# A change to a kernel

A Trainium2 kernel in raw Bass. Each change is traced through the code before it is run; then its result is given, and at the end why.

## The inputs

From the reference program:

~~~python
D_MODEL = 2048
BATCH = 1
SEQ = 512
DEPTH = 1
DEC_BATCH = 8
DEC_SEQ = 1
PAST_LEN = 2048
PAGE_SIZE = 128
N_HEADS = 16
N_KV_HEADS = 2
HEAD_DIM = 64
GROUP = N_HEADS // N_KV_HEADS
ATTN_WIDTH = N_HEADS * HEAD_DIM
KV_WIDTH = N_KV_HEADS * HEAD_DIM
WINDOW = 128
BLOCK = WINDOW
ROPE_THETA = 10000.0
CONV_WIDTH = D_MODEL // 2
CONV_K = 3
D_FF = 5632
PLE_DIM = 256
RMS_EPS = 1e-6
IN_COLS = ATTN_WIDTH + 2 * KV_WIDTH + 3 * CONV_WIDTH + 2 * D_MODEL
kernel_name = "hybrid_swa_sink_shortconv_convffn_step"
_drawn_inputs = setup_inputs
def setup_inputs(seed: int = 0) -> dict:
    key = jax.random.key(seed)
    ks = jax.random.split(key, 26)
    f32 = jnp.float32
    def nrm(k, shape, scale=1.0):
        return jax.random.normal(k, shape, f32) * scale
    def gain(k):
        return 1.0 + 0.05 * jax.random.normal(k, (DEPTH, D_MODEL), f32)
    return {
        "x_prompt": nrm(ks[0], (BATCH, SEQ, D_MODEL)),
        "x_sample": nrm(ks[1], (DEC_BATCH, DEC_SEQ, D_MODEL)),
        "state_attn_k": nrm(ks[2], (DEPTH, DEC_BATCH, WINDOW, N_KV_HEADS, HEAD_DIM)),
        "state_attn_v": nrm(ks[3], (DEPTH, DEC_BATCH, WINDOW, N_KV_HEADS, HEAD_DIM)),
        "state_conv": nrm(ks[4], (DEPTH, DEC_BATCH, CONV_K - 1, CONV_WIDTH)),
        "state_ffn_conv": nrm(ks[5], (DEPTH, DEC_BATCH, CONV_K - 1, D_FF)),
        "p_prompt": nrm(ks[6], (DEPTH, BATCH, SEQ, PLE_DIM)),
        "p_sample": nrm(ks[7], (DEPTH, DEC_BATCH, DEC_SEQ, PLE_DIM)),
        "norm_mix_pre": gain(ks[8]),
        "norm_mix_post": gain(ks[9]),
        "norm_ffn_pre": gain(ks[10]),
        "norm_ffn_post": gain(ks[11]),
        "w_in": nrm(ks[12], (DEPTH, D_MODEL, IN_COLS), D_MODEL ** -0.5),
        "attn_sinks": nrm(ks[13], (DEPTH, N_HEADS), 0.5),
        "conv_w": nrm(ks[14], (DEPTH, CONV_K, CONV_WIDTH), CONV_K ** -0.5),
        "w_attn_branch": nrm(ks[15], (DEPTH, ATTN_WIDTH, D_MODEL), ATTN_WIDTH ** -0.5),
        "w_conv_branch": nrm(ks[16], (DEPTH, CONV_WIDTH, D_MODEL), CONV_WIDTH ** -0.5),
        "b_gate": nrm(ks[17], (DEPTH, 2, D_MODEL), 0.02),
        "w_o": nrm(ks[18], (DEPTH, D_MODEL, D_MODEL), D_MODEL ** -0.5),
        "w_ffn_up": nrm(ks[19], (DEPTH, D_MODEL, 2 * D_FF), D_MODEL ** -0.5),
        "ffn_conv_w": nrm(ks[20], (DEPTH, CONV_K, D_FF), CONV_K ** -0.5),
        "ffn_conv_b": nrm(ks[21], (DEPTH, D_FF), 0.02),
        "w_ffn_down": nrm(ks[22], (DEPTH, D_FF, D_MODEL), D_FF ** -0.5),
        "w_ple": nrm(ks[23], (DEPTH, PLE_DIM, D_MODEL), PLE_DIM ** -0.5),
        "w_ple_gate": nrm(ks[24], (DEPTH, D_MODEL, D_MODEL), D_MODEL ** -0.5),
    }
def setup_inputs(seed=0):
    import zlib
    import numpy as np
    out = dict(_drawn_inputs(seed))
    spreads = {}
    factors = {'attn_sinks': 8.0, 'b_gate': 8.0, 'ffn_conv_b': 5.062}
    for name, (base, spread) in spreads.items():
        noise = np.random.default_rng([zlib.crc32(name.encode()), seed]).standard_normal(out[name].shape)
        drawn = base * np.exp(spread * noise) if base else spread * noise
        out[name] = __import__('jax').numpy.asarray(drawn.astype(out[name].dtype))
    for name, factor in factors.items():
        out[name] = (out[name] * factor).astype(out[name].dtype)
    return out
~~~

## The kernel

This version passes the check below. Parts that the changes do not touch are left out, as marked.

~~~python
from contextlib import ExitStack
import concourse.bass as bass
from concourse import mybir
import numpy as np
P = 128
D = 2048
KD = D // P
TP, TS = 512, 8
T = TP + TS
HALF = T // 2
HD, NH, NKV, GRP = 64, 16, 2, 8
KA = NH * HD // P
# ... lines 13 to 18 left out
EPS = 1e-6
# ... lines 20 to 54 left out
C_MIXPRE, C_MIXPOST, C_FFNPRE, C_FFNPOST = 0, KD, 2 * KD, 3 * KD
C_CONVW = 4 * KD
C_BGATE = C_CONVW + 3 * KA
C_FCONVW = C_BGATE + 2 * KD
C_FCONVB = C_FCONVW + 3 * KF
NCHAN = C_FCONVB + KF
def build(nc, sstream, x_in, p_in, chan_in, sinkp_in, sinks_in, cstate_in, fstate_in,
# ... lines 62 to 65 left out
    with ExitStack() as ctx:
# ... lines 67 to 72 left out
        def at(name, shape, offset, dt=f32):
# ... lines 74 to 82 left out
        def sub(name, shape, dt=f32):
            t_ = at(name, shape, o[0], dt)
            o[0] += -(-int(np.prod(shape[1:])) // 8) * 32
            return t_
# ... lines 87 to 138 left out
        SR = 3 * 32 + GRP
# ... lines 140 to 159 left out
        y_sb = at("y_sb", [P, KD, T], r_g)
# ... lines 161 to 163 left out
        ge = sub("ge", [P, T])
# ... lines 165 to 178 left out
        nv_s = at("nv_s", [P, T], r_c)
# ... lines 180 to 186 left out
        chan = sub("chan", [P, NCHAN])
        ones = sub("ones", [P, P])
        rstd = sub("rstd", [P, T])
        sq_acc = at("sq_acc", [P, 2, HALF], o[0] - XB)
        fs_s = sub("fs_s", [P, KF, TS])
        ctail = sub("ctail", [P, KA, TS + 2])
        ftail = sub("ftail", [P, KF, TS + 2])
        small = sub("small", [P, 6, 8])
        table_out = sub("table_out", [P, 8])
        assert o[0] <= nc.sbuf_usable_end, (o[0], nc.sbuf_usable_end)
        def scratch(name, shape):
            return nc.dram_tensor(name, shape, f32, kind="Internal").ap()
        q_scr = scratch("q_scr", [P, KA, T])
        a_scr = scratch("a_scr", [P, KA, T])
        b_scr = scratch("b_scr", [P, KA, T])
# ... lines 202 to 206 left out
        pair = [ctx.enter_context(nc.psum_tensor(f"pair{i}", [P, 2, 512], f32)) for i in range(4)]
        bank = [pair[2][:, 0, :], pair[2][:, 1, :], pair[3][:, 0, :], pair[3][:, 1, :]]
        def both(i):
            return pair[i][:, :, 0:HALF]
        def two(ap):
            return ap.rearrange("p (h t) -> p h t", h=2)
# ... lines 213 to 222 left out
        def earlier(u, s=None):
# ... lines 224 to 244 left out
        PLE_S = len(SPLIT)
# ... lines 246 to 269 left out
        def x_tile(k):
            return raw4[:, 0:2, k, :] if k < KH else raw4[:, 2:4, k - KH, :]
# ... lines 272 to 278 left out
            c = min(t // 16, 2)
            upper, k = divmod(t - 16 * c, DOWN_NK[c])
            return bool(upper), k, 8 * c + k
        def uppers(t):
# ... lines 283 to 288 stand in the diff
        def raw_of(s, j):
            if s == S_GATE and j in (0, 3, 5):
                k0, half = {0: (0, 0), 3: (KH, 0), 5: (KH, 1)}[j]
                return y_sb[:, k0:k0 + KH, half * HALF:(half + 1) * HALF]
            return slot_raw[HOLDS[s][j]]
        def b12_of(s):
            return y_sb[:, 0:KH, HALF:T] if s == S_GATE else slot_raw["12"]
# ... lines 296 to 303 left out
        def sem(name):
            return ctx.enter_context(nc.semaphore(name))
# ... lines 306 to 318 left out
        sum_ready = sem("sum_ready")
        xsq_summed = sem("xsq_summed")
        inv_ready = sem("inv_ready")
        rstd_ready = sem("rstd_ready")
        dve_step = sem("dve_step")
        pool_set = sem("pool_set")
# ... lines 325 to 395 left out
        u_late = sem("u_late")
        h2_rdy = sem("h2_rdy")
# ... lines 398 to 422 left out
        def _(sp):
# ... lines 424 to 442 left out
            def kv_piece(q, a, b, done):
                c = slice(a % KH * P, (a % KH + b - a) * P)
                sp.dma_start(s_raw[0][q][:, c], sstream[0, q, :, c]).then_inc(done, 16)
# ... lines 446 to 644 left out
        def _(pe):
# ... lines 646 to 649 left out
            def square_sum():
                pe.wait_ge(sq_added, KD - 1)
                for h in range(2):
                    mm = pe.matmul(pair[1][:, h, 0:HALF], ones[:, :],
                                   sqacc1[:, h * HALF:(h + 1) * HALF], start=True, stop=True)
                mm.then_inc(sum_ready, 1)
            pe.wait_ge(pool_set, 1)
            for n in range(9):
                pe.matmul(pair[0][:, 0, 0:P], ones[:, :], ones[:, :], start=True, stop=True)
            for k in range(KD):
# ... lines 660 to 662 left out
                for n, w in enumerate(quarter_of(k)[:2]):
# ... lines 664 to 667 left out
                    for h in range(2):
                        mm = pe.matmul(pair[2 + n][:, h, 0:HALF], w[:, quarter_of(k)[2]], x_half(k, h),
                                       start=k == 0, stop=k == KD - 1, skip_group_check=True)
                mm.then_inc(kv_used, 1)
            def rotate(r):
# ... lines 673 to 682 left out
                for h in range(2):
                    mm = pe.matmul(pair[2][:, h, 0:HALF], rotm[:, :],
                                   src[:, h * HALF:(h + 1) * HALF], start=True, stop=True)
                mm.then_inc(rope_rot, 1)
# ... lines 687 to 691 left out
            def sample_scores():
# ... lines 693 to 696 left out
                for g in range(NKV):
                    for n in range(TS):
                        r = 32 * (2 * g + n % 2)
                        mm = pe.matmul(bank[2 * g][r:r + GRP, (n // 2) * P:(n // 2 + 1) * P],
                                       q_s[HD * g:HD * g + HD, :, n],
                                       k_cache[HD * g:HD * g + HD, n, :], start=True, stop=True)
                    mm.then_inc(ss_ready, 1)
            def sample_turn():
                pe.wait_ge(ss_prob, 1)
                for n in range(TS // 2):
                    mm = pe.transpose(bank[1][:, n * SR:(n + 1) * SR], ss_sb[:, n, :],
                                      ident[0:SR, 0:SR])
                mm.then_inc(ss_turned, 1)
            def sample_values():
                pe.wait_ge(ss_copied, 1)
                for g in range(NKV):
                    for n in range(TS):
                        r = 32 * (2 * g + n % 2)
                        mm = pe.matmul(bank[0][HD * g:HD * g + HD, n * TS:(n + 1) * TS],
                                       v_cache[:, n, HD * g:HD * g + HD], pTs_sb[:, n // 2, r:r + GRP],
                                       start=True, stop=True)
                mm.then_inc(ss_out, 1)
            def scores(n):
# ... lines 720 to 725 left out
                for g in range(NKV):
                    for v in range(2):
                        mm = pe.matmul(bank[g][:, v * 256:(v + 1) * 256],
# ... lines 729 to 731 left out
                    mm.then_inc(sc_ready, 1)
            def turn(n):
# ... lines 734 to 736 left out
                for g in range(NKV):
                    for j in range(2):
                        for v in range(2):
                            mm = pe.transpose(bank[2 + g][:, j * 256 + v * P:j * 256 + (v + 1) * P],
                                              s_sb[:, 2 * g + v, j * P:(j + 1) * P], ident[:, :])
                    mm.then_inc(pT_ready, 1)
            def values(n):
                blk = n // 4
                pe.wait_ge(pT_out, 2 * n + 2)
                for g in range(NKV):
                    for j in range(2):
                        mm = pe.matmul(bank[2][HD * g:HD * g + HD, 0:256],
                                       v_tok[:, blk + j, HD * g:HD * g + HD],
                                       pT_sb[:, 2 * g + j, :], start=(j == 0), stop=(j == 1))
                mm.then_inc(pv_ready, 1)
            def between(u):
# ... lines 753 to 762 left out
                if u in TURN or u in ATT:
                    here[-1] = lambda: (turn(TURN[u]) if u in TURN else None,
# ... lines 765 to 767 left out
                if u == LAST:
                    here[4] = lambda: turn(ATT[u])
# ... lines 770 to 772 left out
            def bank_of(j, parity):
                a, b = banks[(parity, 3, parity, 2, parity, 3, parity)[j]]
                return pair[a][:, b, 0:HALF]
# ... lines 776 to 793 left out
            def x_sum(n):
                if n == 0:
                    pe.wait_ge(inv_ready, 2)
                pe.wait_ge(sq_ready, KD + n + 1)
                for h in range(2):
                    mm = pe.matmul(pair[2][:, h, 0:HALF], ones[:, :],
                                   sq_x[n % 7][:, h * HALF:(h + 1) * HALF],
                                   start=n == 0, stop=False, skip_group_check=True)
                mm.then_inc(xsq_summed, 1)
            def rest_of_sum():
                pe.wait_ge(sq_added, KD - 1 + KD - 7)
                for h in range(2):
                    mm = pe.matmul(pair[2][:, h, 0:HALF], ones[:, :],
# ... lines 807 to 812 stand in the diff
                if u:
                    for e in (c11_out, c12_out, c22_out, c21_out):
                        pe.wait_ge(e, u)
                for k in range(nk * 2):
                    pe.wait_ge((h_rdy, None, u_rdy, None, None, None, xn_rdy)[s],
                               (KD if s == S_GATE else 0) + (min(k + 1, KD - 2) if s == 2 else k + 1))
                    if s == 2 and k >= KD - 2:
                        pe.wait_ge(u_late, k - KD + 3)
                    for n, outs in enumerate((((0, 1), (1, 1)), ((0, 0), (1, 0)))):
                        q = 2 * n + k // KH
                        if k % KH == 0:
                            pe.wait_ge(s_rdy[r % 2][q], 16 * (r // 2 + 1))
                        for h in range(2):
                            src = (y_sb[:, k, h * HALF:(h + 1) * HALF] if s == S_GATE
                                   else x_half(k, h))
                            a, b = outs[h]
                            mm = pe.matmul(pair[a][:, b, 0:HALF],
                                           s_raw[r % 2][q][:, k % KH * P:(k % KH + 1) * P], src,
                                           start=k == 0, stop=k == nk * 2 - 1, skip_group_check=True)
                    if k >= 2:
                        mm.then_inc(v_used, 1)
                    if k in also:
                        also[k]()
            def raw_product(s, u, j, parity):
# ... lines 837 to 842 left out
                for h in range(2):
# ... lines 844 to 856 left out
                    for kk in range(kh):
# ... lines 858 to 860 left out
                        mm = pe.matmul(out, w[:, kk * P:kk * P + P], src[:, k, :],
                                       start=j in (0, 1, 3) and k == 0, stop=k == nk - 1,
                                       skip_group_check=True)
# ... lines 864 to 870 stand in the diff
                for j in range(7):
                    if in_fp32(u, j):
                        raw_product(s, u, j, parity)
# ... lines 874 to 877 left out
            def split_product(s, u, j, parity, weights):
# ... lines 879 to 883 left out
                for h in range(2):
# ... lines 885 to 887 left out
                    for kk in range(kh):
                        k = h * kh + kk
                        for n, (wt, r) in enumerate(((v_hi, hi), (v_hi, lo), (v_lo, hi))):
                            mm = pe.matmul(out, wt[:, slot, kk * P:kk * P + P], r[:, k, :],
# ... lines 892 to 894 left out
                    mm.then_inc(v_used, 1)
# ... lines 896 to 913 left out
            def half_sum(count):
                pe.wait_ge(sq_h_added, count)
                for h in range(2):
                    mm = pe.matmul(pair[2][:, h, 0:HALF], ones[:, :], sq_acc[:, h, :],
                                   start=True, stop=True)
                mm.then_inc(sum_ready, 1)
            def ple_tile(t):
# ... lines 921 to 933 left out
                for kk in range(KP):
                    w = slice((2 * (t % 2) + kk) * P, (2 * (t % 2) + kk + 1) * P)
                    for n, (wt, r) in enumerate(((v_hi, p_hi), (v_hi, p_lo), (v_lo, p_hi))):
                        for h in range(2):
                            mm = pe.matmul(pair[acc][:, h, 0:HALF], wt[:, (PLE_S + i) % 4, w],
                                           r[:, kk, h * HALF:(h + 1) * HALF],
                                           start=kk == 0 and n == 0, stop=kk == KP - 1 and n == 2)
                mm.then_inc(v_used if t % 2 else ple_done, 1)
# ... lines 942 to 945 left out
            def branch_step(m, p, n):
# ... lines 947 to 954 left out
                for h in range(2):
                    pe.wait_ge(v_lo_rdy, 2 * m + (BR_S + h + 1))
                    slot = (BR_S + 2 * p + h) % 4
                    for kk in range(4):
# ... lines 959 to 961 left out
                        for i, (wt, r) in enumerate(((v_hi, br_hi(n, k)), (v_hi, br_lo[n][:, k, :]),
                                                     (v_lo, br_hi(n, k)))):
                            for half in range(2):
                                mm = pe.matmul(pair[2 + p][:, half, 0:HALF],
# ... lines 966 to 968 left out
                    mm.then_inc(v_used, 1)
# ... lines 970 to 984 left out
                    x_sum(t - 10)
            pe.wait_ge(ple_free, KD)
            for s in range(2, S_GATE + 1):
# ... lines 988 to 994 stand in the diff
        def _(act):
            def warm(func, n):
# ... lines 997 to 1002 stand in the diff
            act.wait_ge(pool_set, 1)
            nc.scalar.activation(table_out[:, 6:7], ones[:, 0:1], ACT.Square)
            act.wait_ge(chan_ready, 16)
            for i, (a, b) in enumerate(X_PARTS):
                act.wait_ge(x_part[i], 16 if i < 2 or b % KH == 0 else 48)
                for k in range(a, b):
                    nc.scalar.activation(x_tile(k), two(x_raw[:, k, :]), ACT.Copy,
                                         scale=chan[:, C_MIXPRE + k:C_MIXPRE + k + 1]).then_inc(x_rdy, 1)
# ... lines 1011 to 1014 left out
            warm(ACT.Sqrt, 0)
            root(0)
            bias = chan[:, C_BGATE:C_BGATE + 2 * KD]
            nc.scalar.activation(bias, bias, ACT.Copy, scale=0.5).then_inc(bias_half, 1)
            warm(ACT.Exp, 1)
            def v_high(n):
# ... lines 1021 to 1033 left out
                nc.scalar.activation(v_hi[:, n % 4, 0:width], src, ACT.Copy,
                                     scale=0.5 if u == "br" else 1.0).then_inc(v_hi_rdy, 1)
            def o_high(s, j):
# ... lines 1037 to 1045 left out
                if s == 2 and j in (5, 6):
                    act.wait_ge(sum_ready, 3)
                if s == S_GATE and j == 6:
                    act.wait_ge(y_stored[0], 32)
                for h in range(2):
# ... lines 1051 to 1055 left out
                    else:
                        act.wait_ge((h_rdy, merged_ready, h2_rdy, None, None, None, xn_rdy)[s],
# ... lines 1058 to 1060 left out
            def copied(u, j, dst, done):
                act.wait_ge(v_used, h_of(u, j, 1) + 1)
                a, b = ((0, u % 2), (1, 1), (0, u % 2))[j]
                nc.scalar.activation(dst, pair[a][:, b, 0:HALF], ACT.Copy).then_inc(done, 1)
# ... lines 1065 to 1095 left out
            def plain_unit(s, d11, d12, d22, d21):
                u = SETS[s][0]
                early = 1 if s == 2 else 5
                for j in range(early):
                    o_high(s, j)
                act.wait_ge(v_used, h_of(u, 6, 1) + 1)
                for dst, (a, b), done in ((d11, (0, 1), c11_out), (d12, (1, 1), c12_out),
                                          (d22, (1, 0), c22_out), (d21, (0, 0), c21_out)):
                    if dst is not None:
                        nc.scalar.activation(dst, pair[a][:, b, 0:HALF], ACT.Copy).then_inc(done, 1)
                for j in range(early, 2 if s == 2 else 5):
                    o_high(s, j)
# ... lines 1108 to 1215 left out
            def conv_first(m):
                for n in range(2):
# ... lines 1218 to 1221 left out
                    nc.scalar.activation(cv[n][:, 0:TP], d_h[(U_CONV + 3 * m + 1) % 2][:, n, 0:TP],
                                         ACT.Copy, scale=chan[:, c:c + 1]).then_inc(cv_tap, 1)
            def sample_scaled():
                act.wait_ge(ss_ready, 2)
                act.wait_ge(pool_set, 4)
                for r in (64, 96):
                    nc.scalar.activation(ss_sb[r:r + GRP, :, :],
                                         bank[2][r:r + GRP, :].rearrange("p (n s) -> p n s", n=TS // 2),
                                         ACT.Copy, scale=SCALE).then_inc(ss_scaled, 1)
# ... lines 1231 to 1316 left out
            def raw_row(n):
                nc.scalar.activation(x_tile(n), two(y_sb[:, n, :]), ACT.Copy,
                                     scale=chan[:, C_FFNPRE + n:C_FFNPRE + n + 1]).then_inc(u_rdy, 1)
# ... lines 1320 to 1336 left out
            def gelu(t):
# ... lines 1338 to 1340 left out
                nc.scalar.activation(ge[:, :], fcv[:, :], ACT.Gelu_apprx_tanh,
                                     bias=chan[:, C_FCONVB + t:C_FCONVB + t + 1])\
                  .then_inc(gelu_ready, 1)
            def tap(t):
# ... lines 1345 to 1347 left out
                if t == 0:
                    act.wait_ge(u_late, 3)
                nc.scalar.activation(fcv[:, 0:TP], fzb[t % 2][:, 0:TP], ACT.Copy,
                                     scale=chan[:, C_FCONVW + t:C_FCONVW + t + 1]).then_inc(conv_tap, 1)
# ... lines 1352 to 1371 left out
            plain_unit(2, fzb[0][:, 2:2 + HALF], fzb[0][:, 2 + HALF:2 + T], g_half[0][:, :], None)
# ... lines 1373 to 1380 left out
            warm(ACT.Sqrt, 4)
# ... lines 1382 to 1418 left out
            plain_unit(S_GATE, d[:, 0, 0:HALF], d[:, 0, HALF:T], d[:, 1, HALF:T], d[:, 1, 0:HALF])
# ... lines 1420 to 1423 left out
        def _(dve):
            class Steps:
                k = 0
                def done(self, ins):
                    ins.then_inc(dve_step, 1)
                    self.k += 1
                def wait(self):
                    dve.wait_ge(dve_step, self.k)
            st = Steps()
            def invert(n):
                dst = nv_a if n == 0 else nv_s
                dve.wait_ge(sum_ready, n + 1)
                if n:
                    dve.wait_ge(rstd_ready, n)
                st.done(dve.tensor_scalar(two(dst[:, :]), both(2 if n else 1), 1.0 / D, EPS,
# ... lines 1439 to 1444 stand in the diff
                    ins = dve.tensor_tensor(sqacc1[:, :], sq_a[0][:, :], sq_a[1][:, :], ALU.add)
                else:
                    dve.wait_ge(sq_added, k - 1)
                    ins = dve.tensor_tensor(sqacc1[:, :], sqacc1[:, :], sq_a[k % 2][:, :], ALU.add)
                ins.then_inc(sq_added, 1)
            invert(0)
            def h_row(k):
                dve.wait_ge(kv_used, k + 1)
                dve.tensor_tensor(x_tile(k), x_tile(k), two(rstd[:, :]), ALU.mult).then_inc(h_rdy, 1)
            def states():
                dve.wait_ge(tab_ready, 16 * 8)
                for nb, wcol, state, dst in ((KA, C_CONVW, cst_sb, cs_s), (KF, C_FCONVW, fst_sb, fs_s)):
                    if nb == KF:
                        dve.wait_ge(state_done, 1)
                    for j, o_ in ((0, dst), (1, cst_tmp)):
                        st.done(dve.tensor_tensor(
                            o_[:, 0:nb, :], state[:, :, :, j],
                            chan[:, wcol + nb * j:wcol + nb * (j + 1)].unsqueeze(2)
                            .to_broadcast([P, nb, TS]), ALU.mult))
                    st.wait()
                    dve.tensor_tensor(dst[:, 0:nb, :], dst[:, 0:nb, :], cst_tmp[:, 0:nb, :],
                                      ALU.add).then_inc(state_done, 1)
            def kv_evac(n):
                dve.wait_ge(kv_used, KD)
                dve.tensor_tensor(two((k_in, vT_sb)[n][:, :]), both(2 + n), two(rstd[:, :]), ALU.mult)\
                   .then_inc(kv_out, 1)
            def sine(r):
# ... lines 1472 to 1476 left out
                dve.tensor_tensor(two(rope_s[:, :]), both(2), two(sin[:, :]), ALU.mult)\
                   .then_inc(rope_sin, 1)
            def cosine(r):
                src = d_h[(U_Q + r // 2) % 2][:, r % 2, :] if r < KA else k_in[:, :]
                dve.wait_ge(rope_rot, r + 1)
                dve.tensor_tensor(src, src, cos[:, :], ALU.mult).then_inc(rope_cos, 1)
            def turn_q(r):
# ... lines 1484 to 1487 left out
                dve.tensor_tensor(dst, src, rope_s[:, :], ALU.add).then_inc(rope_done, 1)
# ... lines 1489 to 1500 left out
            def per_row(col):
                return sm[:, col, :].unsqueeze(2).to_broadcast([SR, TS // 2, BLK])
            def sample_max():
                dve.wait_ge(ss_ready, 1)
                dve.wait_ge(pool_set, 4)
                for r in (0, 32):
                    st.done(dve.tensor_scalar(ss_sb[r:r + GRP, :, :],
                                              bank[0][r:r + GRP, :].rearrange("p (n s) -> p n s", n=TS // 2),
                                              SCALE, None, ALU.mult))
                st.wait()
                dve.wait_ge(ss_scaled, 2)
                st.done(dve.tensor_reduce(sm[:, 0, :], ss_sb[:, :, :], AX.X, ALU.max))
                st.wait()
                st.done(dve.tensor_scalar(sm[:, 0, :], sm[:, 0, :], sinks[0:SR, :], None, ALU.max))
                st.wait()
                dve.tensor_scalar(sm[:, 1, :], sm[:, 0, :], -1.0, sinks[0:SR, :], ALU.mult, ALU.add)\
# ... lines 1517 to 1519 left out
            def sample_prob():
                dve.wait_ge(ss_exp, 2)
                st.done(dve.tensor_reduce(sm[:, 3, :], ss_sb[:, :, :], AX.X, ALU.add))
                st.wait()
                st.done(dve.tensor_tensor(sm[:, 3, :], sm[:, 3, :], sm[:, 2, :], ALU.add))
                st.wait()
                st.done(dve.reciprocal(sm[:, 4, :], sm[:, 3, :]))
                st.wait()
                dve.tensor_tensor(ss_sb[:, :, :], ss_sb[:, :, :], per_row(4), ALU.mult)\
# ... lines 1529 to 1539 left out
            def masked(n, g):
# ... lines 1541 to 1545 left out
                for v in range(2):
                    h = 2 * g + v
                    ins = dve.tensor_tensor_reduce(
                        s_sb[:, h, :], bank[g][:, v * 256:(v + 1) * 256], mask_blk[:, :],
                        SCALE, -3.0e38, ALU.add, ALU.max, small[:, 0, h:h + 1])
                st.done(ins)
            def shifts(n):
                st.wait()
# ... lines 1554 to 1556 left out
                st.wait()
                st.done(dve.tensor_scalar(small[:, 1, 0:4], small[:, 0, 0:4], -1.0, None, ALU.mult))
                st.wait()
                dve.tensor_tensor(small[:, 2, 0:4], sk, small[:, 0, 0:4], ALU.subtract)\
                   .then_inc(m_ready, 1)
            def probabilities(n):
# ... lines 1563 to 1565 left out
                st.wait()
                st.done(dve.reciprocal(small[:, 5, 0:4], small[:, 3, 0:4]))
                st.wait()
                dve.tensor_tensor(s_sb[:, :, :], s_sb[:, :, :],
                                  small[:, 5, 0:4].unsqueeze(2).to_broadcast([P, 4, 2 * BLK]),
                                  ALU.mult).then_inc(prob_ready, 1)
            def z_of(m):
                return d_h[(U_CONV + 3 * m + 1) % 2]
            def conv_z(m, n):
# ... lines 1575 to 1578 left out
                dve.tensor_tensor(z, z, d_h[(u + 1) % 2][:, n, :], ALU.mult).then_inc(z_rdy, 1)
# ... lines 1580 to 1591 left out
            def conv_tap0(m, n):
                j = 2 * m + n
                z, c = z_of(m)[:, n, :], cv[n]
                st.wait()
                dve.scalar_tensor_tensor(out=c[:, 2:TP], in0=z[:, 0:TP - 2], scalar=conv_w(0, j),
                                         in1=c[:, 2:TP], op0=ALU.mult, op1=ALU.add).then_inc(cv_rdy, 1)
            def conv_b(m, n):
# ... lines 1599 to 1603 left out
                dve.tensor_tensor(d, d, cv[n][:, :], ALU.mult).then_inc(b_rdy, 1)
# ... lines 1605 to 1608 left out
            def v_low(n):
# ... lines 1610 to 1615 left out
                if SPLIT[n][0] == "br":
                    ins = dve.scalar_tensor_tensor(out=v_lo[:, n % 4, 0:width], in0=src, scalar=0.5,
                                                   in1=high, op0=ALU.mult, op1=ALU.subtract)
                else:
                    ins = dve.tensor_tensor(v_lo[:, n % 4, 0:width], src, high, ALU.subtract)
# ... lines 1621 to 1627 left out
            def s1(u, h):
# ... lines 1629 to 1639 left out
                dve.tensor_tensor(w_src(u, 1, h), quarter(u, 2, h), quarter(u, 3, h), ALU.add)\
# ... lines 1641 to 1706 left out
            def x_bank(u):
                return pair[0][:, u % 2, 0:HALF]
            y_bank, z_bank = pair[1][:, 0, 0:HALF], pair[1][:, 1, 0:HALF]
            def first_unit(s, evac):
# ... lines 1711 to 1724 left out
                both_halves(s3, u + 1)
                evac(u, 9)
                evac(u, 11)
# ... lines 1728 to 1734 stand in the diff
                if s == 1:
                    t2(s, 1)
                    t3(s, 1)
# ... lines 1738 to 1759 left out
            def plain_unit(s):
                u = SETS[s][0]
                if s == 2:
                    for k in range(KH):
                        h2_row(k)
                    dve.wait_ge(h2_rdy, KH)
                    both_halves(t1, s)
                both_halves(s1, u + 1)
                both_halves(s3, u + 1)
                if s == 2:
                    for k in range(KH, KD):
                        h2_row(k)
                    dve.wait_ge(h2_rdy, KD)
                else:
                    both_halves(t1, s)
                both_halves(t2, s)
                if s != 2:
                    both_halves(t3, s)
                    both_halves(t4, s)
                if s == S_GATE:
                    o_low(s, 0)
# ... lines 1781 to 1809 left out
            def unit(u, evac, last):
# ... lines 1811 to 1813 left out
                first = (1, 3, 5, 9) if adds else (9,)
                for i in range(14):
                    if i in first:
# ... lines 1817 to 1835 left out
                    if i not in first:
                        evac(u, i)
            def by(s, evac, first=None):
# ... lines 1839 to 1850 left out
            def sums(u, i, d11, d12, d22):
                if i == 7:
                    produced(u, 3)
                    dve.wait_ge(r1_out, u + 1 - earlier(u))
                    dve.tensor_tensor(d11, y_bank, d11, ALU.add).then_inc(c11_out, 1)
                if i == 9:
                    produced(u, 4)
                    dve.wait_ge(r5_out, u + 1 - earlier(u))
                    dve.tensor_tensor(d22, x_bank(u), d22, ALU.add).then_inc(c22_out, 1)
                if i == 11:
                    produced(u, 5)
                    dve.wait_ge(r2_out, u + 1 - earlier(u))
                    dve.tensor_tensor(d12, z_bank, d12, ALU.add).then_inc(c12_out, 1)
# ... lines 1864 to 1872 left out
            def y_evac(adds, squares=False):
                def evac(u, i):
# ... lines 1875 to 1877 left out
                    if adds and i == 1:
                        produced(u, 0)
                        dve.tensor_tensor(d11, x_bank(u), d11, ALU.add).then_inc(r1_out, 1)
                    if adds and i == (2 if is_first(u) else 3):
                        produced(u, 1)
                        dve.tensor_tensor(d22, z_bank, d22, ALU.add).then_inc(r5_out, 1)
                    if adds and i == 5:
                        produced(u, 2)
                        dve.tensor_tensor(d12, x_bank(u), d12, ALU.add).then_inc(r2_out, 1)
# ... lines 1887 to 1896 left out
                    if i == 13:
                        produced(u, 6)
                        if adds:
                            dve.tensor_tensor(d21, x_bank(u), d21, ALU.add).then_inc(c21_out, 1)
# ... lines 1901 to 1979 left out
            dve.wait_ge(rstd_ready, 1)
# ... lines 1981 to 1984 left out
            def branch(m):
# ... lines 1986 to 1988 left out
                row, g = x_tile(t), two(g_in[m % 2][:, :])
                if m < KD:
                    if m == 0:
                        dve.wait_ge(v_used, h_of(U_O - 1, 6, 1) + 1)
                    dve.scalar_tensor_tensor(out=row, in0=g, scalar=1.0, in1=both(2 + m % 2),
                                             op0=ALU.add, op1=ALU.mult).then_inc(br_free, 1)
                else:
                    if m > KD:
                        dve.wait_ge(merged_ready, t)
                    dve.scalar_tensor_tensor(out=two(ma_sb[:, :]), in0=g, scalar=1.0, in1=both(2 + m % 2),
                                             op0=ALU.add, op1=ALU.mult).then_inc(br_free, 1)
                    dve.wait_ge(br_free, m + 1)
                    dve.tensor_tensor(row, row, two(ma_sb[:, :]), ALU.add).then_inc(merged_ready, 1)
# ... lines 2002 to 2024 left out
                    p_low()
            by(1, wo_evac)
            add_square(U_UP - 1, 2)
# ... lines 2028 to 2035 stand in the diff
                    dve.tensor_tensor(two(y_sb[:, k, :]), two(y_sb[:, k, :]), x_tile(k), ALU.add)\
                       .then_inc(xn_rdy, 1)
                for t in range(4):
                    dve.wait_ge(op_in[t], 64 * turn + 16)
                product(0)
                for k in range(1, KD):
                    product(k)
                    add(k - 1)
                    if k in after:
                        after[k]()
                add(KD - 1)
            v_low(PLE_S + 4)
            invert(1)
            v_low(PLE_S + 5)
            dve.wait_ge(rstd_ready, 2)
            new_x(C_MIXPOST, 0, {3: lambda: v_low(PLE_S + 6), 7: lambda: v_low(PLE_S + 7)})
            def late_row(n):
                dve.wait_ge(xn_rdy, n + 1)
                dve.tensor_scalar(x_tile(n), two(y_sb[:, n, :]), chan[:, C_FFNPRE + n:C_FFNPRE + n + 1],
                                  None, ALU.mult).then_inc(u_late, 1)
            def square_add(n):
                dve.wait_ge(sq_ready, KD + n + 1)
                if n > 7:
                    dve.wait_ge(sq_added, KD - 1 + n - 7)
                dve.tensor_tensor(sq_sum[:, :], sq_x[6][:, :] if n == 7 else sq_sum[:, :], sq_x[n % 7][:, :],
                                  ALU.add).then_inc(sq_added, 1)
            late_row(KD - 2)
# ... lines 2063 to 2070 stand in the diff
                    c = C_FCONVW + n * KF + t
                    return chan[:, c:c + 1]
                if step == 0:
                    if t == 0:
                        dve.wait_ge(u_late, 3)
# ... lines 2076 to 2079 left out
                    dve.scalar_tensor_tensor(out=fcv[:, TP:T], in0=z[:, TP + 2:T + 2], scalar=w(2),
                                             in1=fs_s[:, t, :], op0=ALU.mult, op1=ALU.add)\
                       .then_inc(conv_step, 1)
                    dve.tensor_copy(ftail[:, t, :], z[:, TP:T + 2])
                if step == 1:
                    dve.wait_ge(conv_tap, t + 1)
                    dve.scalar_tensor_tensor(out=fcv[:, 0:TP], in0=z[:, 1:TP + 1], scalar=w(1),
                                             in1=fcv[:, 0:TP], op0=ALU.mult, op1=ALU.add)\
                       .then_inc(conv_step, 1)
                if step == 2:
                    dve.wait_ge(conv_step, 2 * t + 2)
                    dve.scalar_tensor_tensor(out=fcv[:, 0:TP], in0=z[:, 2:TP + 2], scalar=w(2),
                                             in1=fcv[:, 0:TP], op0=ALU.mult, op1=ALU.add)\
                       .then_inc(fconv_ready, 1)
            def f_out(t):
                u = U_UP + t
# ... lines 2096 to 2102 stand in the diff
                    for c in (0, 1):
                        dve.wait_ge(x_stored[c], 16)
                elif uppers(t):
                    dve.wait_ge(up_stored, 48 * uppers(t))
                dst = fo if upper else f_low[:, k, :, :]
                dve.tensor_tensor(dst[:, 0, :], ge[:, 0:HALF], x_bank(u), ALU.mult)\
                   .then_inc(c21_out, 1)
                dve.wait_ge(c22_out, u + 1)
                dve.tensor_tensor(dst[:, 1, :], ge[:, HALF:T], g_half[t % 2][:, :], ALU.mult)\
# ... lines 2112 to 2132 left out
            def up_evac(u, i):
                t = u - U_UP
                z = fzb[u % 2]
                late = 7 if t == 1 else 0
                if t == 1 and i == 5:
# ... lines 2138 to 2144 stand in the diff
                    f_out(t - 1)
                if t and i in (5, 7, 8, 9):
                    form(t - 1, {5: 1, 7: 2, 8: 6, 9: 4}[i])
                sums(u, i, z[:, 2:2 + HALF], z[:, 2 + HALF:2 + T], g_half[u % 2][:, :])
            dve.wait_ge(pool_set, 6)
            by(2, up_evac)
            def first_down(u, i):
                if u == U_DOWN and i <= 2:
                    conv(KF - 1, i)
                if u == U_DOWN and i == 5:
                    form(KF - 1, 1)
# ... lines 2156 to 2158 left out
                y_evac(False)(u, i)
            by(3, first_down)
            by(4, y_evac(True))
# ... lines 2162 to 2169 stand in the diff
                return d_first if u == U_GATE else d_sb[u % 2]
            def gate_mul(u, n):
                i = u - U_GATE
# ... lines 2173 to 2175 left out
                dve.tensor_tensor(d[:, n, :], d[:, n, :], pl[:, n, :], ALU.mult).then_inc(gated, 1)
            def gate_add(u, n):
# ... lines 2178 to 2181 left out
                xx = xx_sb[u % 2][:, n, :] if i else y_sb[:, n, :]
                dve.wait_ge(gated, 2 * i + n + 1)
                dve.tensor_tensor(d[:, n, :], d[:, n, :], xx, ALU.add).then_inc(x_out, 1)
# ... lines 2185 to 2201 left out
        def _(pool):
            pool.memset(ones[:, :], 1.0).then_inc(pool_set, 1)
            pool.memset(kT_sb[:, 0:BLK], 0.0).then_inc(pool_set, 1)
            pool.memset(v_tok[:, 0, :], 0.0).then_inc(pool_set, 1)
# ... lines 2206 to 2217 left out
            pool.memset(ss_sb[:, :, :], 0.0).then_inc(pool_set, 1)
# ... lines 2219 to 2243 left out
            def add_first_sum(u):
# ... lines 2245 to 2254 left out
                    pool.wait_ge(s1_dma, 32 * summed(u - 1))
                pool.dma_start(s_one[:, 0:n], sstream[r_of(u), 2, :, 0:n]).then_inc(s1_dma, 16)
                pool.wait_ge(s1_dma, 32 * summed(u) - 16)
                pool.dma_start(s_one[:, 0:n], sstream[r_of(u), 3, :, 0:n], accum_op=ALU.add).then_inc(s1_dma, 16)
            for u in range(U_O + 1, U_UP):
                add_first_sum(u)
            pool.wait_ge(u_rdy, KD - 2)
            pool.wait_ge(u_late, 2)
            for c in (2, 3):
                pool.wait_ge(x_stored[c], 16)
            for z in fzb:
                pool.memset(z[:, 0:2], 0.0).then_inc(pool_set, 1)
# ... lines 2267 to 2272 left out
def kernel(**inputs):
# ... lines 2274 to 2283 left out
    def quads(w1, w2, k1, k2):
        nk, nt = len(k1), w1.shape[1] // P
        out = np.zeros((nt, 4, P, KH * P), f)
        for n, (w, k) in enumerate(((w1, k1), (w1, k2), (w2, k1), (w2, k2))):
            rows = np.concatenate([w[P * b:P * b + P] for b in k])
            out[:, n, :, :nk * P] = (rows.reshape(nk, P, nt, P).transpose(2, 1, 0, 3)
# ... lines 2290 to 2301 left out
    gates = quads(w_in[:, g0:g0 + D], w_in[:, g0 + D:g0 + 2 * D], lower, upper)
# ... lines 2303 to 2318 left out
    chan = np.concatenate([cols(v["norm_mix_pre"]), cols(v["norm_mix_post"]),
# ... lines 2320 to 2325 left out
    for quadrant in range(4):
# ... lines 2327 to 2346 left out
    feeds = dict(
        sstream=sstream, x=x, p=p, chan=chan, sinkp=sinkp, sinks=sinks,
# ... lines 2349 to 2382 left out
~~~

## The check

Each version is built for the chip and then run in the instruction-level simulator with its race detector on. The run must end, and the outputs must be finite and agree with the reference within bounds. A version can fail by a data race, a semaphore race, a deadlock, NaN or inf, wrong values, a read of memory that it has not written, or a refusal by the build. The simulator fills memory that was never written with NaN and refuses most reads of bytes that still belong to an earlier tile.

## Change 1, to the kernel above

~~~diff
--- before.py
+++ after.py
@@ -283,6 +283,9 @@
             return sum(f_tile(w)[0] for w in range(t))
         def lowers(t):
             return t - uppers(t)
+        QT = T // 4
+        def group_of(n, g):
+            return pair[n][:, g // 2, g % 2 * QT:g % 2 * QT + QT]
         def halves(s, h):
             kh = SETS[s][2] // 2
             return slice(h * kh, (h + 1) * kh)
@@ -807,6 +810,13 @@
                                    sq_sum[:, h * HALF:(h + 1) * HALF],
                                    start=False, stop=True, skip_group_check=True)
                 mm.then_inc(sum_ready, 1)
+            def spread(n):
+                pe.wait_ge(rstd_ready, n + 1)
+                for g in range(4):
+                    rows = slice(32 * g, 32 * g + 32)
+                    mm = pe.matmul(group_of(3, g), ones[rows, :], rstd[rows, 0:QT],
+                                   start=True, stop=True)
+                mm.then_inc(sum_ready, 1)
             def plain_unit(s, also={}):
                 u, _, nk = SETS[s]
                 r = r_of(u)
@@ -864,7 +874,7 @@
                     mm.then_inc(v_used, 1)
             def first_unit(s):
                 if SETS[s][0] in PLAIN:
-                    plain_unit(s, {7: rest_of_sum} if s == 2 else {})
+                    plain_unit(s, {7: rest_of_sum, 11: lambda: spread(2)} if s == 2 else {})
                     return
                 mixed_unit(s, SETS[s][0], 0)
             def mixed_unit(s, u, parity):
@@ -988,7 +998,9 @@
                 if s == S_GATE:
                     half_sum(2 + 4 * N_O + 4 * 8)
                     for n in range(14):
-                        pe.matmul(pair[3][:, n % 2, 0:HALF], ones[:, :], chan[:, 0:HALF],
+                        if n == 6:
+                            spread(3)
+                        pe.matmul(pair[0][:, n % 2, 0:HALF], ones[:, :], chan[:, 0:HALF],
                                   start=True, stop=True)
                 units(s)
         @block.scalar
@@ -997,6 +1009,10 @@
                 nc.scalar.activation(table_out[:, n:n + 1], chan[:, 0:1], func)
             def root(n):
                 act.wait_ge(inv_ready, n + 1)
+                if n >= 2:
+                    nc.scalar.activation(rstd[:, 0:QT], nv_s[:, 0:QT], ACT.Sqrt, scale=1.0 / 1024)\
+                      .then_inc(rstd_ready, 1)
+                    return
                 src = nv_a if n == 0 else nv_s
                 nc.scalar.activation(rstd[:, :], src[:, :], ACT.Sqrt).then_inc(rstd_ready, 1)
             act.dma_start(chan[:, :], chan_in).then_inc(chan_ready, 16)
@@ -1439,6 +1455,15 @@
                                           ALU.mult, ALU.add))
                 st.wait()
                 dve.reciprocal(dst[:, :], dst[:, :]).then_inc(inv_ready, 1)
+            def invert_grouped(n):
+                dve.wait_ge(sum_ready, 2 * n - 1)
+                dve.wait_ge(rstd_ready, n)
+                for g in range(4):
+                    rows = slice(32 * g, 32 * g + 32)
+                    st.done(dve.tensor_scalar(nv_s[rows, 0:QT], group_of(2, g)[rows, :], 1.0 / D, EPS,
+                                              ALU.mult, ALU.add))
+                st.wait()
+                dve.reciprocal(nv_s[:, 0:QT], nv_s[:, 0:QT]).then_inc(inv_ready, 1)
             for k in range(1, KD):
                 dve.wait_ge(sq_ready, k + 1)
                 if k == 1:
@@ -1728,7 +1753,7 @@
                 evac(u, 13)
             def h2_row(k):
                 rows_done(U_UP, k)
-                dve.tensor_tensor(x_tile(k), x_tile(k), two(rstd[:, :]), ALU.mult).then_inc(h2_rdy, 1)
+                dve.tensor_tensor(x_tile(k), x_tile(k), both(3), ALU.mult).then_inc(h2_rdy, 1)
             def early_unit(s, evac):
                 u = SETS[s][0]
                 nxt = s_of(u + 1, 0)
@@ -2028,8 +2053,9 @@
             add_square(U_UP - 1, 3)
             def new_x(gain, turn, after={}):
                 def product(k):
-                    dve.scalar_tensor_tensor(out=y_sb[:, k, :], in0=y_sb[:, k, :],
-                                             scalar=chan[:, gain + k:gain + k + 1], in1=rstd[:, :],
+                    dve.scalar_tensor_tensor(out=two(y_sb[:, k, :]), in0=two(y_sb[:, k, :]),
+                                             scalar=chan[:, gain + k:gain + k + 1],
+                                             in1=both(3) if turn else two(rstd[:, :]),
                                              op0=ALU.mult, op1=ALU.mult).then_inc(xu_rdy, 1)
                 def add(k):
                     dve.wait_ge(xu_rdy, KD * turn + k + 1)
@@ -2063,8 +2089,8 @@
             late_row(KD - 1)
             for n in range(7, KD):
                 square_add(n)
-            invert(2)
-            dve.wait_ge(rstd_ready, 3)
+            invert_grouped(2)
+            dve.wait_ge(sum_ready, 4)
             def conv(t, step):
                 z = fzb[t % 2]
                 def w(n):
@@ -2096,7 +2122,7 @@
                 produced(u, 6)
                 dve.wait_ge(gelu_ready, t + 1)
                 if t == 0:
-                    st.done(dve.tensor_tensor(ge[:, :], ge[:, :], rstd[:, :], ALU.mult))
+                    st.done(dve.tensor_tensor(two(ge[:, :]), two(ge[:, :]), both(3), ALU.mult))
                     st.wait()
                 upper, k, _ = f_tile(t)
                 if t == 0:
@@ -2138,7 +2164,7 @@
                     first = fzb[0][:, 2:2 + T]
                     dve.wait_ge(c11_out, U_UP + 1)
                     dve.wait_ge(c12_out, U_UP + 1)
-                    dve.tensor_tensor(first, first, rstd[:, :], ALU.mult).then_inc(u_late, 1)
+                    dve.tensor_tensor(two(first), two(first), both(3), ALU.mult).then_inc(u_late, 1)
                 if t and late <= i <= late + 2:
                     conv(t - 1, i - late)
                 if t and i == (11 if t == 1 else 6):
@@ -2162,8 +2188,8 @@
             by(5, y_evac(True, True))
             add_square(U_GATE - 1, 2)
             add_square(U_GATE - 1, 3)
-            invert(3)
-            dve.wait_ge(rstd_ready, 4)
+            invert_grouped(3)
+            dve.wait_ge(sum_ready, 6)
             new_x(C_FFNPOST, 1)
             dve.wait_ge(xn_rdy, 2 * KD)
             def d_of(u):
~~~

### Trace

1. Hunks in order.
- `QT = 130`; `group_of(n, g)` is bank g//2 of `pair[n]`, columns 0:130 or 130:260.
- PE `spread(n)`: waits `rstd_ready`, four K=32 matmuls into `pair[3]`, increments `sum_ready`.
- `first_unit(2)` gains `spread(2)` at k=11.
- S_GATE: warm-up matmuls move from `pair[3]` to `pair[0]`; `spread(3)` goes before n=6.
- ACT `root(n>=2)`: `rstd[:, 0:130]` = sqrt(nv_s/1024).
- DVE `invert_grouped`: reads `pair[2]` by quadrant and writes `nv_s[:, 0:130]`.
- `h2_row`, `new_x` (turn 1), `f_out` (t=0) and `up_evac` (t=1) read `both(3)`.
- The waits after the third and fourth inversions move from `rstd_ready` 3 and 4 to `sum_ready` 4 and 6.

2. Arithmetic. T=520 and HALF=260. Group 0 is bank 0 columns 0:130, group 1 is bank 0 columns 130:260, and groups 2 and 3 are the same ranges of bank 1. `both(3)` is `[:, :, 0:260]`, so the four groups cover it exactly. Rows 32g..32g+31 of `nv_s` take group g of the sums. The ones matmul over all 128 partitions left each column's total on every partition, so any quadrant may be used. ACT gives sqrt(inv/1024) = rstd/32, and a ones sum over 32 rows restores rstd on all 128 output partitions. No scale error.

3. `sum_ready`. The printed PE increments become: `square_sum` 1, the first `half_sum` 2, `rest_of_sum` 3, `spread(2)` 4, the S_GATE `half_sum` 5, `spread(3)` 6. `2 * n - 1` gives 3 for n=2 and 5 for n=3. The following waits of 4 and 6 agree. `invert(1)` still waits 2. One engine makes all these increments. The printed ACT wait `act.wait_ge(sum_ready, 3)` keeps its meaning. Waits on this semaphore in omitted lines cannot be judged.

4. `rstd_ready` and `inv_ready` rise once per inversion as before. `spread(2)` waits 3 and `spread(3)` waits 4, each produced by `root(n)` after `inv_ready` n+1.

5. Can PE stall forever at k=11? It needs `root(2)`, hence `invert_grouped(2)`, hence `sum_ready` 3, sent by PE at k=7. Before it, DVE runs `late_row` and `square_add`, and `square_add` feeds `rest_of_sum` itself; none needs k=12 onward. `h2_row` uses `rows_done(U_UP, k)`, but only after `sum_ready` 4, by which time PE has moved on. The exact place of `root(2)` on ACT is omitted. DVE already waited on it before producing h2 rows, and ACT's `o_high` for s=2 names `h2_rdy` as its input wait, which points to `root(2)` before `plain_unit(2)`. No cycle appears.

6. At S_GATE, `half_sum` (5) precedes the loop, six warm-ups run, then PE waits for `rstd_ready` 4. DVE reaches `invert_grouped(3)` right after its last `add_square`, and ACT's root follows. This chain also closes; xn rows are needed only by the unit after the loop.

7. Who still uses `pair[3]` when `spread(2)` writes it? `branch_step` and the PLE tiles are earlier; `pe.wait_ge(ple_free, KD)` stands before s=2. `plain_unit` writes only pairs 0 and 1, `x_bank`, `y_bank` and `z_bank` are also there, and the s=2 sum is in pair 2. The old S_GATE warm-ups on `pair[3]` moved away. Its contents therefore last through `h2_row`, the t=1 scaling and `f_out(0)`.

8. Do the warm-ups now clobber `pair[0]` before its last evacuation? The last unit ends with `dve.tensor_tensor(d21, x_bank(u), d21, ALU.add).then_inc(c21_out, 1)`. `half_sum(2 + 4 * N_O + 4 * 8)` waits for the sum over the squared quarters, which follow that addition. The other parity belongs to an earlier unit whose quarters are in the same count. The following unit opens with `start=k == 0` on the same engine. This is ordered by `sq_h_added`, though the bodies of `add_square` are omitted.

9. SBUF reuse. `root(2)` overwrites `rstd` last read by `new_x(C_MIXPOST, 0)`; each `add` waited on `xu_rdy`, and `inv_ready` 3 comes later on DVE. `root(3)` follows `spread(2)` by way of `sum_ready` 4. `nv_s` is rewritten after `dve.wait_ge(rstd_ready, n)`. Its four pieces are ordered before the reciprocal by `st.wait()`. Every printed later user of full `rstd` now reads `both(3)`.

10. Operand legality. Each changed DVE instruction has one PSUM tensor, both(3) or a group, beside SBUF operands, which respects the Trainium skill's PSUM page. With `both(3)`, shapes are [128,2,260] on all sides. Quadrant slices start at 0, 32, 64 and 96 on both input and output. `spread` operands share start partition 32g, a legal row tile, and write fp32 of 130 columns inside one bank.

11. Suspicion: groups 0 and 1 are different row tiles writing one bank back to back, as are 2 and 3. The Trainium skill's PSUM page says different row tiles may not write one bank at the same time and that software must separate them; no wait stands between them. This is a genuine silicon hazard. The tensor engine page says matmuls start and complete in program order, but also that row tiles overlap in time, so that order does not remove it. The columns are disjoint, each has `start=True, stop=True`, no sum crosses groups, and one queue issues them. Whether the check models overlap inside one engine is not shown. A detector of accesses by different engines finds nothing here.

12. `start=True` for group 1 clears bank 0's bits after group 0 finished its single matmul, leaving the data. DVE sees every column written, so no NaN read follows.

13. Weighing. Counts, lifetimes and scales close. The riskiest new access is the pair of row-tile writes into one bank of `pair[3]`; for readers it is closed by `mm.then_inc(sum_ready, 1)` on the last matmul, but only queue order covers the writes against each other. Forecast: it passes, with a PSUM bank conflict (B) as the main alternative.

Verdict before the run: it passes the check (chance of passing: 62 in 100).

### Result

The version failed with a data race.

~~~text
PsumBankConflict: PSUM bank conflict (core 0): PE WRITE(pair3) and the earlier PE WRITE(pair3) both use PSUM bank 6, partitions 0-31, and nothing orders them: the earlier instruction is PE instruction #8543 and engine PE is only synchronized with PE instructions through #8526. PSUM collision: two Tensor Engine matmuls from different row tiles (stationary operands at SBUF partitions 0 and 32, tiling mode 32x128) write the same PSUM bank quadrant (partitions 0-127 and 0-127) without ordering. The PE array runs different row tiles of one tiling mode concurrently; on trn2 this is NRT error 1004 (PSUM_COLLISION) at 4 or more fp32 columns per matmul and silently wrong sums at 1-2 columns.
Prior Instruction I-9906 :  PE Matmult wait:S[rstd_ready]>=3 out=[dt.float32@pair3_set:[[1024, 128], [1, 130]]] in=[dt.float32@rstd_161_set:[[520, 32], [1, 130]], dt.float32@ones_160_set:[[128, 32], [1, 128]]] start_tensor_calc=True stop_tensor_calc=True tile_size=(32, 128) tile_position=(0, 0) 
Current Instruction I-9907 :  PE Matmult out=[dt.float32@pair3_set+130:[[1024, 128], [1, 130]]] in=[dt.float32@rstd_161_set+16640:[[520, 32], [1, 130]], dt.float32@ones_160_set+4096:[[128, 32], [1, 128]]] start_tensor_calc=True stop_tensor_calc=True tile_size=(32, 128) tile_position=(32, 0) 
~~~

## Trying a fix

Step 11 already found this fault. Instructions I-9906 and I-9907 are `spread(2)`'s groups 0 and 1: row tiles (0, 0) and (32, 0), columns 0 and 130 of bank 6. Groups 2 and 3 repeat the slip in the pair's other bank. Each second write needs a PE wait for its bank's first write.

~~~diff
--- before.py
+++ after.py
@@ -322,4 +322,5 @@
         sum_ready = sem("sum_ready")
         xsq_summed = sem("xsq_summed")
+        spread_half = sem("spread_half")
         inv_ready = sem("inv_ready")
         rstd_ready = sem("rstd_ready")
@@ -813,8 +814,12 @@
             def spread(n):
                 pe.wait_ge(rstd_ready, n + 1)
-                for g in range(4):
+                for g in (0, 2, 1, 3):
                     rows = slice(32 * g, 32 * g + 32)
+                    if g == 1:
+                        pe.wait_ge(spread_half, n - 1)
                     mm = pe.matmul(group_of(3, g), ones[rows, :], rstd[rows, 0:QT],
                                    start=True, stop=True)
+                    if g == 2:
+                        mm.then_inc(spread_half, 1)
                 mm.then_inc(sum_ready, 1)
             def plain_unit(s, also={}):
~~~

Groups 0 and 2 write different banks. Matmuls complete in order, so group 2's increment covers both, and groups 1 and 3 start only after it. The counts are 1 for `spread(2)` and 2 for `spread(3)`; `sum_ready` still rises once, on group 3. One more semaphore must fit, and the run stopped before the S_GATE warm-ups on `pair[0]` and the second spread were tested. Those lifetimes look closed, so passing is likely. Chance of passing: 82 in 100.

The patched version passed the check.

The run bears out the forecast: ordering the two writes of each bank is enough, and the second spread and the moved warm-ups pass as well. The check covers this, while the patched version was not run on a chip. The patch cures the fault and keeps the change whole. Groups 0 and 2 may still run together, but group 1 also waits for group 2, whose bank it does not touch.

## Why change 1 failed

The Trainium skill's PSUM page decides the case: different row tiles must not write one PSUM bank and quadrant at the same time, and software must separate them. Disjoint columns do not help.

Before the change, `square_sum` and `half_sum` used all 128 rows of `ones`, so they had no row tiles, and `sample_scores` gave each `HD * g` its own `bank[2 * g]`.

A chip would be harmed too: each matmul writes 130 columns, well past the 4 from which the error is measured.

The trace in hindsight. Step 11 found the exact pair and called it "a genuine silicon hazard", then let it go because "Whether the check models overlap inside one engine is not shown" and "A detector of accesses by different engines finds nothing here". The second sentence assumed a detector limited to different engines. The stated check includes a race detector, and the PSUM page gives this very TensorE pair as raising the collision error. The printed slices, their start partitions and the bank index `g // 2` in `group_of` decided the case before the run.

Step 12's "after group 0 finished its single matmul" assumes the same missing order, since nothing made group 0 finish before group 1 began to write. Step 13's "only queue order covers the writes against each other" named the gap and still forecast a pass. Row tiles can run concurrently, so ordered issue was no cover.

The scale in step 2 and the `sum_ready` counts in step 3 hold.

To carry over. When a change slices matmul operands by partition groups, list each matmul's row tile and output bank; matmuls from different row tiles of one tiling mode into the same bank and quadrant can collide unless a wait or an explicit drain orders them, even with disjoint columns and a single issuing queue.
